# A change to a kernel

A Trainium2 kernel in Tile. Each change is traced through the code before it is run; then its result is given, and at the end why.

## The inputs

From the reference program:

~~~python
D_MODEL = 1024
BATCH = 1
SEQ = 2048
DEPTH = 1
CTX_LEN = 256
GRID_W = 64
W_CONV = D_MODEL
W_LRU = D_MODEL
LRU_BLOCKS = 8
LRU_BW = W_LRU // LRU_BLOCKS
CONV_A_WIDTH = 3
CONV_B_WIDTH = 4
LRU_C = 8.0
RMS_EPS = 1e-6
PROJ_WIDTHS = (W_CONV, W_CONV, W_CONV, W_CONV, W_LRU, W_LRU, D_MODEL, D_MODEL)
SPLIT_POINTS = tuple(int(v) for v in np.cumsum(PROJ_WIDTHS)[:-1])
D_IN = int(sum(PROJ_WIDTHS))
kernel_name = "hybrid_shortconv_rglru_dit_block"
_drawn_inputs = setup_inputs
def setup_inputs(seed: int = 0) -> dict:
    key = jax.random.key(seed)
    ks = jax.random.split(key, 20)
    f32 = jnp.float32
    nrm = lambda k, shape, s: jax.random.normal(k, shape, f32) * s
    x = nrm(ks[0], (BATCH, SEQ, D_MODEL), 1.0)
    c = nrm(ks[1], (BATCH, D_MODEL), 1.0)
    ctx = nrm(ks[2], (BATCH, CTX_LEN, D_MODEL), 1.0)
    c_ctx = nrm(ks[3], (D_MODEL,), 1.0)
    w_ada = nrm(ks[4], (DEPTH, D_MODEL, 3 * D_MODEL), D_MODEL ** -0.5)
    b_ada = nrm(ks[5], (DEPTH, 3 * D_MODEL), 0.02)
    norm_g = 1.0 + nrm(ks[6], (DEPTH, D_MODEL), 0.05)
    w_in = nrm(ks[7], (DEPTH, D_MODEL, D_IN), D_MODEL ** -0.5)
    conv3_w = nrm(ks[8], (DEPTH, CONV_A_WIDTH, W_CONV), CONV_A_WIDTH ** -0.5)
    conv4_w = nrm(ks[9], (DEPTH, CONV_B_WIDTH, W_LRU), CONV_B_WIDTH ** -0.5)
    conv4_b = nrm(ks[10], (DEPTH, W_LRU), 0.02)
    lru_wr = nrm(ks[11], (DEPTH, 2, LRU_BLOCKS, LRU_BW, LRU_BW), LRU_BW ** -0.5)
    lru_br = nrm(ks[12], (DEPTH, 2, W_LRU), 0.02)
    lru_wi = nrm(ks[13], (DEPTH, 2, LRU_BLOCKS, LRU_BW, LRU_BW), LRU_BW ** -0.5)
    lru_bi = nrm(ks[14], (DEPTH, 2, W_LRU), 0.02)
    a_pow = jax.random.uniform(ks[15], (DEPTH, 2, W_LRU), f32, 0.9, 0.999)
    base = a_pow ** (1.0 / LRU_C)
    lru_lambda = jnp.log(base) - jnp.log1p(-base)
    w_out_a = nrm(ks[16], (DEPTH, W_CONV, D_MODEL), W_CONV ** -0.5)
    w_out_b = nrm(ks[17], (DEPTH, W_LRU, D_MODEL), W_LRU ** -0.5)
    w_o = nrm(ks[18], (DEPTH, D_MODEL, D_MODEL), D_MODEL ** -0.5)
    final_g = 1.0 + nrm(ks[19], (D_MODEL,), 0.05)
    return {"x": x, "c": c, "ctx": ctx, "c_ctx": c_ctx, "w_ada": w_ada, "b_ada": b_ada,
            "norm_g": norm_g, "w_in": w_in, "conv3_w": conv3_w, "conv4_w": conv4_w,
            "conv4_b": conv4_b, "lru_wr": lru_wr, "lru_br": lru_br, "lru_wi": lru_wi,
            "lru_bi": lru_bi, "lru_lambda": lru_lambda, "w_out_a": w_out_a,
            "w_out_b": w_out_b, "w_o": w_o, "final_g": final_g}
def setup_inputs(seed=0):
    import zlib
    import numpy as np
    out = dict(_drawn_inputs(seed))
    spreads = {}
    factors = {'ctx': 10.762, 'lru_br': 26.868, 'lru_bi': 8.0}
    for name, (base, spread) in spreads.items():
        noise = np.random.default_rng([zlib.crc32(name.encode()), seed]).standard_normal(out[name].shape)
        drawn = base * np.exp(spread * noise) if base else spread * noise
        out[name] = __import__('jax').numpy.asarray(drawn.astype(out[name].dtype))
    for name, factor in factors.items():
        out[name] = (out[name] * factor).astype(out[name].dtype)
    return out
~~~

## The kernel

This version passes the check below. Lines that stand in the diff are not repeated here, as marked.

~~~python
from contextlib import ExitStack
import concourse.bass as bass
import concourse.tile as tile
from concourse import mybir
from concourse._compat import with_exitstack
F32 = mybir.dt.float32
F32R = mybir.dt.float32r
AF = mybir.ActivationFunctionType
ALU = mybir.AluOpType
PSUM = bass.MemoryType.PSUM
P = 128
D = 1024
K = D // P
SEQ = 2048
CTX = 256
T = 512
NT = SEQ // T
ROW = 64
EPS = 1e-6
PARAMS = (("g", K), ("bada", 3 * K), ("w3", 3 * K), ("w4", 4 * K), ("b4", K), ("br", 2 * K),
# ... lines 21 to 27 stand in the diff
    def load(dst, src):
        nc.sync.dma_start(out=dst, in_=src)
    def stt(o, a, s, b, op0, op1, **kw):
        dve.scalar_tensor_tensor(o, a, s, b, op0=op0, op1=op1, **kw)
    M, AD, SU = ALU.mult, ALU.add, ALU.subtract
    ps = ctx.enter_context(tc.tile_pool(name="ps", bufs=6, space=PSUM))
    bd = ctx.enter_context(tc.tile_pool(name="bd", bufs=2, space=PSUM))
    cst = ctx.enter_context(tc.tile_pool(name="cst", bufs=1))
    big = ctx.enter_context(tc.tile_pool(name="big", bufs=4))
    wp = ctx.enter_context(tc.tile_pool(name="wp", bufs=2))
    def acc(name):
        return ps.tile([P, T], F32, tag="acc", name=name)
    h_dram = tc.dram_tile([2, P, K, T], F32, name="h_dram")
    pk_dram = tc.dram_tile([K, 2, P, 3, T], F32, name="pk_dram")
    yl_dram = tc.dram_tile([K, NT, P, T], F32, name="yl_dram")
    pa_dram = tc.dram_tile([K, NT, P, T], F32, name="pa_dram")
# ... lines 44 to 49 stand in the diff
        o += n
    def col(nme, j):
        return pv[nme][:, j:j + 1]
    ones = cst.tile([P, P], F32, name="ones")
    dve.memset(ones, 1.0)
    epsd = cst.tile([P, 1], F32, name="epsd")
    dve.memset(epsd, EPS)
    sc = cst.tile([P, K, 2], F32, name="sc")
    A(sc[:, :, 0], pv["c"], AF.Sigmoid)
    A(sc[:, :, 1], pv["cc"], AF.Sigmoid)
    dve.tensor_mul(sc[:, :, 0], sc[:, :, 0], pv["c"])
    dve.tensor_mul(sc[:, :, 1], sc[:, :, 1], pv["cc"])
    ns = cst.tile([P, 2 * K], F32, name="ns")
    hs = cst.tile([P, 2 * K], F32, name="hs")
# ... lines 64 to 87 stand in the diff
            order += [win[4 * K + c], win[2 * K + c], win[c], win[K + c], win[3 * K + c]]
        order += [win[6 * K + d] for d in range(K)]
        order += [woa[d] for d in range(K)]
    for hf in range(2):
        order += [win[5 * K + c] for c in range(K)]
# ... lines 93 to 100 stand in the diff
        for a, b in ((wh, xh), (wl, xh), (wh, xl)):
# ... lines 102 to 125 stand in the diff
    def bcast_sum(src):
        a = acc("ss")
        n = src.shape[-1]
        pe.matmul(a[:, :n], ones, src, start=True, stop=True)
        return a[:, :n]
    def pq(tag, name, dt=F32R):
# ... lines 132 to 158 stand in the diff
        q = s0.tile([P, 2 * K], F32, name="q")
        stt(t0, lam, -1.0, lam, M, ALU.max)
        A(t0, t0, AF.Exp, scale=-1.0)
        dve.tensor_scalar(q, t0, 2.0, None, op0=AD)
        dve.reciprocal(q, q)
        dve.tensor_mul(q, q, t0)
        dve.tensor_mul(t0, q, q)
        dve.memset(t1, 1.0 / 19)
        for j in range(17, 0, -2):
            dve.tensor_mul(t1, t1, t0)
            dve.tensor_scalar(t1, t1, 1.0 / j, None, op0=AD)
        dve.tensor_mul(t1, t1, q)
        dve.tensor_scalar(q, lam, -1.0, 0.0, op0=M, op1=ALU.max)
# ... lines 172 to 323 stand in the diff
                        dve.tensor_copy(st[:, c, 0:1], pk[:, 2, T - 1:T])
                        if half == 1:
                            for tt in (1, 0):
                                pk = S[tt]
                                init = st[:, c, 1:2] if tt else S[1][:, 1, 0:1]
                                scan(pk[:, 1, ::-1], pk[:, 0, ::-1], pk[:, 1, ::-1], init)
# ... lines 330 to 512 stand in the diff
    import concourse.tile as _tile
    from concourse import mybir as _mybir
    from concourse.bass_utils import run_bass_kernel_spmd as _run
    g = {k: _np.asarray(v) for k, v in inputs.items()}
    def cols(v):
        return v.reshape(-1, P).T
    def blocks(w):
        return w.reshape(K, P, -1, P).transpose(2, 1, 0, 3)
    par = _np.concatenate([cols(v) for v in (
# ... lines 522 to 531 stand in the diff
        "wgate": wa[:, 2 * D:].T.reshape(K, P, D),
        "crow": g["c"].reshape(1, D),
        "win": blocks(g["w_in"][0]),
        "woa": blocks(g["w_out_a"][0]),
        "wob": blocks(g["w_out_b"][0]),
        "wo": blocks(g["w_o"][0]),
        "lru": lw.transpose(2, 3, 0, 1, 4).reshape(K, P, 4, P),
    }
    feed = {k: _np.ascontiguousarray(v) for k, v in feed.items()}
    nc = _bacc.Bacc("TRN2", target_bir_lowering=False, num_devices=1)
    args = [nc.dram_tensor(k, v.shape, _mybir.dt.from_np(v.dtype), kind="ExternalInput").ap()
            for k, v in feed.items()]
    o = nc.dram_tensor("outT", (K, P, SEQ), F32, kind="ExternalOutput").ap()
    with _tile.TileContext(nc) as tc:
        trunk(tc, *args, o)
    r = _run(nc, [feed], core_ids=[0])
    y = r.results[0]["outT"]
    return _np.ascontiguousarray(y.reshape(D, SEQ).T).reshape(1, SEQ, D)
~~~

## The check

Each version is built for the chip and then run in the instruction-level simulator with its race detector on. The run must end, and the outputs must be finite and agree with the reference within bounds. A version can fail by a data race, a semaphore race, a deadlock, NaN or inf, wrong values, a read of memory that it has not written, or a refusal by the build. The simulator fills memory that was never written with NaN and refuses most reads of bytes that still belong to an earlier tile. Tile gives a tile its slot at its first write; tiles of one tag take their slots in the order in which the code first writes them, while other ready work may be reordered; a deadlock over slots is found when the kernel is built.

## Change 1, to the kernel above

~~~diff
--- before.py
+++ after.py
@@ -21,7 +21,7 @@
           ("bi", 2 * K), ("lam", 2 * K), ("fg", K), ("c", K), ("cc", K))
 NPAR = sum(n for _, n in PARAMS)
 @with_exitstack
-def trunk(ctx: ExitStack, tc: tile.TileContext, par, xT, ctxT, wada, wgate, crow, win, woa, wob, wo, lru, out):
+def trunk(ctx: ExitStack, tc: tile.TileContext, par, eye2, xT, ctxT, wada, wgate, crow, win, woa, wob, wo, lru, out):
     nc = tc.nc
     act, dve, pe = nc.scalar, nc.vector, nc.tensor
     A = act.activation
@@ -44,6 +44,8 @@
     ctx.enter_context(tc.manual_schedule())
     pr = cst.tile([P, NPAR], F32, name="pr")
     load(pr, par)
+    eye = cst.tile([2, 2], F32, name="eye")
+    load(eye, eye2)
     pv, o = {}, 0
     for nme, n in PARAMS:
         pv[nme] = pr[:, o:o + n]
@@ -64,24 +66,6 @@
     st = cst.tile([P, K, 2], F32, name="st")
     ab = cst.tile([P, 2, 2, K], F32, name="ab")
     gate = cst.tile([P, K], F32, name="gate")
-    class Stream:
-        def __init__(self, srcs):
-            self.srcs, self.raw, self.hl = srcs, {}, {}
-        def fetch(self, i):
-            if i < len(self.srcs) and i not in self.raw:
-                r = wp.tile([P, K, P], F32, tag="wr", name=f"wr{i}")
-                load(r, self.srcs[i])
-                self.raw[i] = r
-        def split(self, i):
-            if i >= len(self.srcs):
-                return
-            self.fetch(i)
-            hi = wp.tile([P, K, P], F32R, tag="wh", name=f"wh{i}")
-            lo = wp.tile([P, K, P], F32R, tag="wl", name=f"wl{i}")
-            A(hi, self.raw[i], AF.Copy)
-            dve.tensor_sub(lo, self.raw[i], hi)
-            self.hl[i] = (hi, lo)
-            self.fetch(i + 1)
     order = []
     for hf in range(2):
         for c in range(K):
@@ -93,8 +77,24 @@
         order += [win[7 * K + d] for d in range(K)]
         order += [wob[d] for d in range(K)]
         order += [wo[d] for d in range(K)]
-    ws = Stream(order)
-    pos = [0]
+    raws, parts, special = {}, {}, {}
+    def fetch(i):
+        if i < len(order) and i not in raws:
+            raws[i] = wp.tile([P, K, P], F32, tag="wr", name=f"wr{i}")
+            load(raws[i], order[i])
+    def split(i):
+        if i >= len(order):
+            return
+        fetch(i)
+        if i in special:
+            hi, lo = special[i]()
+        else:
+            hi = wp.tile([P, K, P], F32R, tag="wh", name=f"wh{i}")
+            lo = wp.tile([P, K, P], F32R, tag="wl", name=f"wl{i}")
+        A(hi, raws[i], AF.Copy)
+        dve.tensor_sub(lo, raws[i], hi)
+        parts[i] = (hi, lo)
+        fetch(i + 1)
     def gemm(dst, w, x):
         (wh, wl), (xh, xl) = w, x
         n = 0
@@ -102,24 +102,13 @@
             for k in range(K):
                 pe.matmul(dst, a[:, k, :], b[:, k, :], start=n == 0, stop=n == 3 * K - 1)
                 n += 1
-    def block(x, after, mid=None, pre=None):
-        i = pos[0]
-        pos[0] += 1
-        w = ws.hl.pop(i)
-        if pre:
-            pre(ws.raw[i])
-        for t in range(2):
-            a = acc(f"a{i}_{t}")
-            gemm(a, w, x[t])
-            if t == 0:
-                ws.split(i + 1)
-            if mid:
-                mid(t)
-            after(t, a)
-        ws.raw.pop(i)
+    def unit(i, t, x):
+        a = acc(f"a{i}_{t}")
+        gemm(a, parts[i], x[t])
+        return a
     def rsq(dst, ss, tmp):
-        A(dst, ss, AF.Sqrt, bias=epsd, scale=1.0 / D)
-        dve.reciprocal(dst, dst)
+        A(dst, ss, AF.Ln, bias=epsd, scale=1.0 / D)
+        A(dst, dst, AF.Exp, scale=-0.5)
         stt(tmp, dst, -0.5 / D, dst, M, M)
         stt(tmp, ss, D * EPS, tmp, AD, M)
         stt(dst, tmp, 1.5, dst, AD, M)
@@ -132,27 +121,35 @@
         return big.tile([P, K, T], dt, tag=tag, name=name)
     def pair(tag, name):
         return [(pq(tag, f"{name}{t}h"), pq(tag, f"{name}{t}l")) for t in range(2)]
-    def mod(x, k, v=0):
-        dve.tensor_scalar(x, x, ab[:, v, 0, k:k + 1], ab[:, v, 1, k:k + 1], op0=M, op1=AD)
+    lag = []
+    def flush():
+        while lag:
+            lag.pop(0)()
     def put(dst, k, x):
-        A(dst[0][:, k, :], x, AF.Copy)
-        dve.tensor_sub(dst[1][:, k, :], x, dst[0][:, k, :])
+        hi, lo = dst[0][:, k, :], dst[1][:, k, :]
+        A(hi, x, AF.Copy)
+        lag.append(lambda: dve.tensor_sub(lo, x, hi))
+    def put_h(dst, k, x):
+        hi, lo = dst[0][:, k, :], dst[1][:, k, :]
+        b = ab[:, 0, 1, k:k + 1]
+        A(hi, x, AF.Identity, bias=b)
+        lag.append(lambda: stt(lo, x, b, hi, AD, SU))
+    def mod(x, rs, k, v=0):
+        stt(x, x, ab[:, v, 0, k:k + 1], rs, M, M)
     hT = pair("P", "hA")
     cxs = ExitStack()
     cx = cxs.enter_context(tc.tile_pool(name="cx", bufs=1))
     with tc.tile_pool(name="s0", bufs=1) as s0:
         xs = [pq("Q", f"xs{t}", F32) for t in range(2)]
-        load(xs[0], xT[0])
+        hc = cx.tile([P, K, CTX], F32, name="hc")
         wcs = {}
         def wload(m):
-            wcs[m] = s0.tile([P, K, 2, 2 * P], F32, tag="wc", name=f"wc{m}", bufs=2)
+            wcs[m] = s0.tile([P, K, 4 * P], F32, tag="wc", name=f"wc{m}", bufs=2)
             load(wcs[m], wada[m])
         wload(0)
         wload(1)
-        hc = cx.tile([P, K, CTX], F32, name="hc")
+        load(xs[0], xT[0])
         load(hc, ctxT)
-        load(xs[1], xT[1])
-        ws.fetch(0)
         lam = pv["lam"]
         t0 = s0.tile([P, 2 * K], F32, name="t0")
         t1 = s0.tile([P, 2 * K], F32, name="t1")
@@ -172,152 +169,179 @@
         stt(t1, t1, 2.0, q, M, AD)
         dve.tensor_scalar(ns, t1, -8.0, None, op0=M)
         dve.tensor_scalar(hs, t1, 4.0, None, op0=M)
-        sq = s0.tile([P, T], F32, name="sq")
-        tm = s0.tile([P, T], F32, name="tm")
-        def norm(x, n, name):
-            s = s0.tile([P, T], F32, tag="ssum", name=f"ssum{name}", bufs=2)[:, :n]
+        rss = {}
+        def sums(x, n, key):
+            s = rss[key] = s0.tile([P, n], F32, name=f"rs{key}")
             A(s, x[:, 0, :], AF.Square)
             for k in range(1, K):
-                A(sq[:, :n], x[:, k, :], AF.Square)
-                dve.tensor_add(s, s, sq[:, :n])
-            rsq(s, bcast_sum(s), tm[:, :n])
+                sq = s0.tile([P, T], F32, tag="sq", name="sq", bufs=2)[:, :n]
+                A(sq, x[:, k, :], AF.Square)
+                dve.tensor_add(s, s, sq)
+        def rs_of(key, n):
+            rsq(rss[key], bcast_sum(rss[key]), s0.tile([P, T], F32, tag="sq", name="tm", bufs=2)[:, :n])
+        mods = acc("mods")
+        mv = mods[:, :32].rearrange("p (m a j v) -> p m a j v", m=4, a=2, j=2)
+        rows = {}
+        def matvec(m):
+            r = acc(f"row{m}")[:2, :]
             for k in range(K):
-                dve.tensor_mul(x[:, k, :], x[:, k, :], s)
-        norm(xs[0], T, 0)
-        mods = acc("mods")
-        mv = mods[:, :4 * 2 * 2 * 2].rearrange("p (m a j v) -> p m a j v", m=4, a=2, j=2)
-        for m in range(4):
-            if m >= 2:
-                wload(m)
+                pe.matmul(r, sc[:, k, :], wcs[m][:, k, :], start=k == 0, stop=k == K - 1)
+            rows[m] = s0.tile([2, 4 * P], F32, tag="rows", name=f"rows{m}", bufs=2)
+            A(rows[m], r, AF.Copy)
+        def turn(m):
             for a in range(2):
                 for j in range(2):
-                    for k in range(K):
-                        pe.matmul(mv[:, m, a, j, :], wcs[m][:, k, a, j * P:(j + 1) * P], sc[:, k, :],
-                                  start=k == 0, stop=k == K - 1)
-        norm(hc, CTX, 2)
-        norm(xs[1], T, 1)
-        for v in range(2):
-            for j in range(2):
-                s_, b_ = ab[:, v, 0, j::2], ab[:, v, 1, j::2]
-                dve.tensor_add(s_, mv[:, :, 0, j, v], pv["bada"][:, K + j:2 * K:2])
-                stt(s_, s_, 1.0, pv["g"][:, j::2], AD, M)
-                dve.tensor_add(b_, mv[:, :, 1, j, v], pv["bada"][:, j:K:2])
-        ws.split(0)
+                    q_ = (2 * a + j) * P
+                    pe.matmul(mv[:, m, a, j, :], rows[m][:, q_:q_ + P], eye, start=True, stop=True)
+            k = 2 * m
+            for v in range(2):
+                s_, b_ = ab[:, v, 0, k:k + 2], ab[:, v, 1, k:k + 2]
+                dve.tensor_add(s_, mv[:, m, 0, :, v], pv["bada"][:, K + k:K + k + 2])
+                dve.tensor_add(b_, mv[:, m, 1, :, v], pv["bada"][:, k:k + 2])
+                stt(s_, s_, 1.0, pv["g"][:, k:k + 2], AD, M)
+        def hbuild(t, m):
+            for k in (2 * m, 2 * m + 1):
+                mod(xs[t][:, k, :], rss[t], k)
+                put_h(hT[t], k, xs[t][:, k, :])
+        matvec(0)
+        matvec(1)
+        wload(2)
+        wload(3)
+        fetch(0)
+        load(xs[1], xT[1])
+        fetch(1)
+        sums(xs[0], T, 0)
+        rs_of(0, T)
+        turn(0)
+        hbuild(0, 0)
+        sums(hc, CTX, 2)
+        rs_of(2, CTX)
+        matvec(2)
+        turn(1)
+        hbuild(0, 1)
+        matvec(3)
+        turn(2)
+        hbuild(0, 2)
+        split(0)
+        turn(3)
+        hbuild(0, 3)
+        flush()
+        load(h_dram[0], xs[0])
+        sums(xs[1], T, 1)
+        first = [unit(0, 0, hT)]
+        split(1)
+        first.append(unit(1, 0, hT))
+        rs_of(1, T)
+        for m in range(4):
+            hbuild(1, m)
+        flush()
+        load(h_dram[1], xs[1])
         for k in range(K):
-            mod(hc[:, k, :], k, 1)
-        for t in range(2):
-            for k in range(K):
-                mod(xs[t][:, k, :], k)
-                put(hT[t], k, xs[t][:, k, :])
-            load(h_dram[t], xs[t])
+            mod(hc[:, k, :], rss[2], k, 1)
+            dve.tensor_scalar(hc[:, k, :], hc[:, k, :], ab[:, 1, 1, k:k + 1], None, op0=AD)
     for half in range(2):
+        base = half * 7 * K
         ya = pair("Q", f"ya{half}")
         with tc.tile_pool(name=f"lp{half}", bufs=1) as lp:
             def lt(tag, bufs=1, shape=(P, T), dt=F32):
                 return lp.tile(list(shape), dt, tag=tag, name=tag, bufs=bufs)
-            for c in range(K):
-                wr = lt("br", 1, (P, 4, P))
-                load(wr, lru[c])
-                bh = lt("bh", 1, (P, 4, P), F32R)
-                bl = lt("bl", 1, (P, 4, P), F32R)
-                A(bh, wr, AF.Copy)
-                dve.tensor_sub(bl, wr, bh)
+            def scan(o, a, u, init):
+                dve.tensor_tensor_scan(o, a, u, init, op0=M, op1=AD)
+            wrs = {}
+            def bd_fetch(c):
+                if c < K:
+                    wrs[c] = lt("br", 1, (P, 4, P))
+                    load(wrs[c], lru[c])
+            bd_fetch(0)
+            def step(c):
                 S = {}
-                def conv4(a, xc, n, r):
+                i0 = base + 5 * c
+                def bd_split():
+                    S["bw"] = lt("bh", 1, (P, 4, P), F32R), lt("bl", 1, (P, 4, P), F32R)
+                    A(S["bw"][0], wrs[c], AF.Copy)
+                    dve.tensor_sub(S["bw"][1], wrs[c], S["bw"][0])
+                    bd_fetch(c + 1)
+                def conv4(a, xc, r):
                     A(xc, a, AF.Identity, scale=col("w4", 2 * K + c), bias=col("b4", c))
                     av = a.rearrange("p (g r) -> p g r", r=r)
                     xv = xc.rearrange("p (g r) -> p g r", r=r)
                     stt(xv[:, :, 2:], av[:, :, :r - 2], col("w4", c), xv[:, :, 2:], M, AD)
                     stt(xv[:, :, 1:], av[:, :, :r - 1], col("w4", K + c), xv[:, :, 1:], M, AD)
                     stt(xv[:, :, :r - 1], av[:, :, 1:], col("w4", 3 * K + c), xv[:, :, :r - 1], M, AD)
-                def split_x(xc, n):
-                    xh, xl = lt("xh", 1, dt=F32R), lt("xl", 1, dt=F32R)
-                    A(xh[:, :n], xc, AF.Copy)
-                    dve.tensor_sub(xl[:, :n], xc, xh[:, :n])
-                    return xh[:, :n], xl[:, :n]
-                def bdmm(dst, g, x):
-                    for n, (w, v) in enumerate(((bh, x[0]), (bl, x[0]), (bh, x[1]))):
-                        pe.matmul(dst, w[:, g, :], v, start=n == 0, stop=n == 2)
-                def gates(t, d, g, n=T):
-                    r, i, a = S[t, d]
-                    for j, (dst, b) in enumerate(((r, "br"), (i, "bi"))):
-                        A(dst, g[j], AF.Sigmoid, bias=col(b, d * K + c))
-                def decay(t, dirs=(0, 1)):
-                    for d in dirs:
-                        r, i, a = S[t, d]
-                        A(a, r, AF.Exp, scale=ns[:, d * K + c:d * K + c + 1])
-                        A(r, r, AF.Tanh, scale=hs[:, d * K + c:d * K + c + 1])
-                    for d in dirs:
-                        A(S[t, d][0], S[t, d][0], AF.Sqrt)
-                def drive(t, xc):
-                    for d in range(2):
-                        r, i, a = S[t, d]
-                        dve.tensor_mul(i, i, xc)
-                        stt(r, a, 1.0, r, AD, M)
-                        dve.tensor_mul(i, i, r)
+                def split_x(xc):
+                    n = xc.shape[-1]
+                    xh, xl = lt("xh", 1, dt=F32R)[:, :n], lt("xl", 1, dt=F32R)[:, :n]
+                    A(xh, xc, AF.Copy)
+                    dve.tensor_sub(xl, xc, xh)
+                    S["x"] = (xh, xl)
                 def alloc_gates(t, n=T):
                     pk = lt("pk", 2, (P, 3, T))
                     S[t, 0] = [lt(x)[:, :n] for x in ("rf", "if", "af")]
                     S[t, 1] = [lt("rb")[:, :n], pk[:, 1, :n], pk[:, 0, :n]]
                     S[t] = pk
-                def scan(o, a, u, init):
-                    dve.tensor_tensor_scan(o, a, u, init, op0=M, op1=AD)
-                def bdpair(t, d, x, n=T):
-                    g = []
+                def bdmm(t, d, n=T):
+                    (bh, bl), (xh, xl) = S["bw"], S["x"]
+                    S["g"] = g = []
+                    p_ = bd.tile([P, T], F32, tag="bd", name="bdp") if n < T else None
                     for j in range(2):
-                        p_ = bd.tile([P, T], F32, tag="bd", name="bdp")[:, :n]
-                        bdmm(p_, 2 * d + j, x)
-                        g.append(p_)
-                    gates(t, d, g, n)
-                if half == 0:
-                    def pre(raw):
-                        a = acc("ac")[:, :CTX]
-                        for k in range(K):
-                            pe.matmul(a, raw[:, k, :], hc[:, k, :], start=k == 0, stop=k == K - 1)
-                        xc = lt("xc", 2)[:, :CTX]
-                        conv4(a, xc, CTX, CTX)
-                        S["cx"] = (xc, split_x(xc, CTX))
-                else:
-                    pre = None
-                def mid_l(t):
-                    if half == 0 and t == 0:
-                        xc, x = S["cx"]
-                        alloc_gates("c", CTX)
-                        for d in range(2):
-                            bdpair("c", d, x, CTX)
-                        decay("c")
-                        drive("c", xc)
-                        pk = S["c"]
-                        r, i, a = S["c", 0]
-                        scan(pk[:, 2, :CTX], a, i, 0.0)
-                        dve.tensor_copy(st[:, c, 0:1], pk[:, 2, CTX - 1:CTX])
-                        r, i, a = S["c", 1]
-                        scan(i[:, ::-1], a[:, ::-1], i[:, ::-1], 0.0)
-                        dve.tensor_copy(st[:, c, 1:2], i[:, 0:1])
-                def aft_l(t, a):
-                    xc = lt("xc", 2)
-                    conv4(a, xc, T, ROW)
-                    S["xc", t] = xc
-                    if t == 0:
-                        S["x"] = split_x(xc, T)
-                block(hT, aft_l, mid_l, pre)
-                def mid_g(t):
-                    if t == 0:
-                        alloc_gates(0)
-                    bdpair(0, t, S["x"])
-                    if t == 1:
-                        S["x"] = split_x(S["xc", 1], T)
-                        decay(0)
-                def aft_g(t, a):
+                        if n < T:
+                            q_ = p_[:, j * n:(j + 1) * n]
+                        else:
+                            q_ = bd.tile([P, T], F32, tag="bd", name="bdp")
+                        for m, (w, v) in enumerate(((bh, xh), (bl, xh), (bh, xl))):
+                            pe.matmul(q_, w[:, 2 * d + j, :], v, start=m == 0, stop=m == 2)
+                        g.append(q_)
+                def sig(t, d):
+                    for q_, dst, b in zip(S["g"], S[t, d], ("br", "bi")):
+                        A(dst, q_, AF.Sigmoid, bias=col(b, d * K + c))
+                def decay(t):
+                    for d in range(2):
+                        r, i, a = S[t, d]
+                        A(a, r, AF.Exp, scale=ns[:, d * K + c:d * K + c + 1])
+                        A(r, r, AF.Tanh, scale=hs[:, d * K + c:d * K + c + 1])
+                    for d in range(2):
+                        A(S[t, d][0], S[t, d][0], AF.Sqrt)
+                def drive(t, xc, d):
+                    r, i, a = S[t, d]
+                    dve.tensor_mul(i, i, xc)
+                    stt(r, a, 1.0, r, AD, M)
+                    dve.tensor_mul(i, i, r)
+                def cx_gemm():
+                    a = acc("ac")[:, :CTX]
+                    for k in range(K):
+                        pe.matmul(a, raws[i0][:, k, :], hc[:, k, :], start=k == 0, stop=k == K - 1)
+                    S["xcc"] = lt("xc", 2)[:, :CTX]
+                    conv4(a, S["xcc"], CTX)
+                    split_x(S["xcc"])
+                def cx_bd():
+                    alloc_gates("c", CTX)
+                    for d in range(2):
+                        bdmm("c", d, CTX)
+                        sig("c", d)
+                def cx_scan():
+                    decay("c")
+                    pk = S["c"]
+                    drive("c", S["xcc"], 0)
+                    r, i, a = S["c", 0]
+                    scan(pk[:, 2, :CTX], a, i, 0.0)
+                    dve.tensor_copy(st[:, c, 0:1], pk[:, 2, CTX - 1:CTX])
+                    drive("c", S["xcc"], 1)
+                    r, i, a = S["c", 1]
+                    scan(i[:, ::-1], a[:, ::-1], i[:, ::-1], 0.0)
+                    dve.tensor_copy(st[:, c, 1:2], i[:, 0:1])
+                def conv_x(t, a):
+                    S["xc", t] = lt("xc", 2)
+                    conv4(a, S["xc", t], ROW)
+                def gc(t, a):
                     S["gc", t] = lt("gc", 2)
                     A(S["gc", t], a, AF.Copy)
-                block(hT, aft_g, mid_g)
-                def finish(t):
+                def scans(t):
                     pk = S[t]
-                    drive(t, S["xc", t])
+                    drive(t, S["xc", t], 0)
                     r, i, a = S[t, 0]
                     init = st[:, c, 0:1] if t == 0 else S[0][:, 2, T - 1:T]
                     scan(pk[:, 2, :], a, i, init)
+                    drive(t, S["xc", t], 1)
                     if half == 0:
                         load(pk_dram[c, t], pk)
                     if t == 1:
@@ -330,183 +354,337 @@
                                 dve.tensor_add(pk[:, 2, :], pk[:, 2, :], pk[:, 1, :])
                                 load(yl_dram[c, 2 + tt], pk[:, 2, :])
                             dve.tensor_copy(st[:, c, 1:2], S[0][:, 1, 0:1])
-                def conv3(t):
+                def conv3(t, a):
                     cv = S["gc", t]
-                    y = lt("cn", 2)
+                    dve.tensor_mul(cv, a, cv)
+                    y = S["y", t] = lt("cn", 2)
                     dve.tensor_scalar(y, cv, col("w3", K + c), None, op0=M)
                     cv_, yv = (z.rearrange("p (g r) -> p g r", r=ROW) for z in (cv, y))
                     stt(yv[:, :, 1:], cv_[:, :, :ROW - 1], col("w3", c), yv[:, :, 1:], M, AD)
                     stt(yv[:, :, :ROW - 1], cv_[:, :, 1:], col("w3", 2 * K + c), yv[:, :, :ROW - 1], M, AD)
-                    S["y", t] = y
-                def mid_v(t):
-                    if t == 0:
-                        alloc_gates(1)
-                    bdpair(1, t, S["x"])
-                def aft_v(t, a):
-                    dve.tensor_mul(S["gc", t], a, S["gc", t])
-                    conv3(t)
-                    if t == 0:
-                        finish(0)
-                    else:
-                        decay(1)
-                block(hT, aft_v, mid_v)
-                def aft_b(t, a):
+                def gb(t, a):
                     dve.tensor_mul(S["y", t], S["y", t], a)
-                    if t == 0:
-                        finish(1)
-                block(hT, aft_b)
-                def aft_z(t, a):
+                def za(t, a):
                     sg = lt("sg", 2)
                     A(sg, a, AF.Sigmoid)
                     dve.tensor_mul(sg, sg, a)
                     dve.tensor_mul(S["y", t], S["y", t], sg)
+                    flush()
                     put(ya[t], c, S["y", t])
-                block(hT, aft_z)
+                if half == 0 and c == 0:
+                    bd_split()
+                    conv_x(0, first[0])
+                    gc(0, first[1])
+                    cx_gemm()
+                    a = unit(i0, 1, hT)
+                    split(i0 + 2)
+                    cx_bd()
+                    conv_x(1, a)
+                    cx_scan()
+                    a = unit(i0 + 1, 1, hT)
+                    split(i0 + 3)
+                    gc(1, a)
+                    split_x(S["xc", 0])
+                    alloc_gates(0)
+                    a = unit(i0 + 2, 0, hT)
+                    bdmm(0, 0)
+                    sig(0, 0)
+                    bdmm(0, 1)
+                    sig(0, 1)
+                    decay(0)
+                    split_x(S["xc", 1])
+                    conv3(0, a)
+                    scans(0)
+                else:
+                    if half == 0:
+                        cx_gemm()
+                    a = unit(i0, 0, hT)
+                    bd_split()
+                    if half == 0:
+                        cx_bd()
+                    conv_x(0, a)
+                    if half == 0:
+                        cx_scan()
+                    split_x(S["xc", 0])
+                    flush()
+                    a = unit(i0, 1, hT)
+                    split(i0 + 2)
+                    conv_x(1, a)
+                    a = unit(i0 + 1, 0, hT)
+                    gc(0, a)
+                    alloc_gates(0)
+                    bdmm(0, 0)
+                    sig(0, 0)
+                    a = unit(i0 + 1, 1, hT)
+                    bdmm(0, 1)
+                    split(i0 + 3)
+                    gc(1, a)
+                    sig(0, 1)
+                    split_x(S["xc", 1])
+                    decay(0)
+                    a = unit(i0 + 2, 0, hT)
+                    conv3(0, a)
+                    scans(0)
+                a = unit(i0 + 2, 1, hT)
+                alloc_gates(1)
+                bdmm(1, 0)
+                split(i0 + 4)
+                sig(1, 0)
+                conv3(1, a)
+                a = unit(i0 + 3, 0, hT)
+                bdmm(1, 1)
+                sig(1, 1)
+                decay(1)
+                gb(0, a)
+                a = unit(i0 + 3, 1, hT)
+                split(i0 + 5)
+                gb(1, a)
+                scans(1)
+                a = unit(i0 + 4, 0, hT)
+                za(0, a)
+                a = unit(i0 + 4, 1, hT)
+                split(i0 + 6)
+                za(1, a)
+            for c in range(K):
+                step(c)
+            flush()
         if half == 0:
             cxs.close()
         with tc.tile_pool(name=f"op{half}", bufs=1) as op:
-            sgs = {}
-            rst = {}
-            def aft_m(d):
-                def f(t, a):
-                    if half == 0:
-                        n = 2 * d + t
-                        tt, k = 2 + n // K, n % K
-                        xp = op.tile([P, T], F32, tag="xp", name="xp", bufs=3)
-                        load(xp, xT[tt, :, k, :])
-                        if k == 0:
-                            rst[tt] = op.tile([P, T], F32, tag=f"ss{tt}", name=f"ss{tt}")
-                            A(rst[tt], xp, AF.Square)
+            sgs, rst, xps = {}, {}, {}
+            def xfetch(n):
+                if half == 0 and n < 16:
+                    xps[n] = op.tile([P, 2, T], F32, tag="xp", name=f"xp{n}", bufs=3)
+                    load(xps[n], xT[2 + n % 8 // 4, :, 2 * (n % 4):2 * (n % 4) + 2, :])
+            xfetch(0)
+            xfetch(1)
+            i0 = base + 5 * K
+            for n in range(2 * K):
+                d, t = n // 2, n % 2
+                a = unit(i0 + d, t, hT)
+                if t:
+                    split(i0 + d + 2)
+                s = sgs[d, t] = op.tile([P, T], F32, tag="sm", name="sm", bufs=16)
+                A(s, a, AF.Sigmoid)
+                if half == 0 and n < 8:
+                    tt, x = 2 + n // 4, xps.pop(n)
+                    if n % 4 == 0:
+                        rst[tt] = op.tile([P, T], F32, tag=f"ss{tt}", name=f"ss{tt}")
+                    for j in range(2):
+                        if n % 4 == 0 and j == 0:
+                            A(rst[tt], x[:, 0, :], AF.Square)
                         else:
-                            A(xp, xp, AF.Square)
-                            dve.tensor_add(rst[tt], rst[tt], xp)
-                    s = op.tile([P, T], F32, tag="sm", name="sm", bufs=16)
-                    A(s, a, AF.Sigmoid)
-                    sgs[d, t] = s
-                return f
-            for d in range(K):
-                block(hT, aft_m(d))
+                            A(x[:, j, :], x[:, j, :], AF.Square)
+                            dve.tensor_add(rst[tt], rst[tt], x[:, j, :])
+                    xfetch(n + 2)
+                if half == 0 and n in (8, 10):
+                    tt = 2 + (n - 8) // 2
+                    rsq(rst[tt], bcast_sum(rst[tt]), op.tile([P, T], F32, tag="tm", name="tm2"))
             if half == 0:
                 hN = pair("P", "hB")
-                tm2 = op.tile([P, T], F32, tag="xp", name="tm2", bufs=3)
-                for tt in (2, 3):
-                    rsq(rst[tt], bcast_sum(rst[tt]), tm2)
-            def aft_o(d):
-                def f(t, a):
-                    s = sgs[d, t]
-                    dve.tensor_mul(s, s, a)
-                    load(pa_dram[d, 2 * half + t], s)
-                    if half == 0:
-                        n = 2 * d + t
-                        tt, k = n // K, n % K
-                        xp = op.tile([P, T], F32, tag="xp", name="xp2", bufs=3)
-                        load(xp, xT[2 + tt, :, k, :])
-                        dve.tensor_mul(xp, xp, rst[2 + tt])
-                        mod(xp, k)
-                        put(hN[tt], k, xp)
-                return f
-            for d in range(K):
-                block(ya, aft_o(d))
+            i0 = base + 6 * K
+            for n in range(2 * K):
+                d, t = n // 2, n % 2
+                a = unit(i0 + d, t, ya)
+                if t:
+                    split(i0 + d + 2)
+                s = sgs[d, t]
+                dve.tensor_mul(s, s, a)
+                load(pa_dram[d, 2 * half + t], s)
+                if half == 0 and n < 8:
+                    x, tt = xps.pop(8 + n), n // 4
+                    for j in range(2):
+                        k = 2 * (n % 4) + j
+                        mod(x[:, j, :], rst[2 + tt], k)
+                        put_h(hN[tt], k, x[:, j, :])
+                    flush()
+                    xfetch(n + 10)
         if half == 0:
             hT = hN
+    bp = ctx.enter_context(tc.tile_pool(name="bp", bufs=1))
+    tail = []
+    def w4(name):
+        return bp.tile([P, 2, T], F32, tag="w4", name=name, bufs=8)
+    def tmp(name):
+        return bp.tile([P, T], F32, tag="tp", name=name, bufs=7)
+    lds, ldq = [], []
     for half in (1, 0):
-        with tc.tile_pool(name=f"bp{half}", bufs=1) as bp:
-            yb = pair("Q" if half else "P", f"yb{half}")
-            def w4(name):
-                return bp.tile([P, 2, T], F32, tag="w4", name=name, bufs=8)
-            def ld(src, d):
-                x = bp.tile([P, 2, T], F32, tag="ld", name="ld", bufs=2)
-                load(x, src)
-                return x
-            def tmp(name):
-                return bp.tile([P, T], F32, tag="tp", name=name, bufs=4)
-            def halfsrc(dr, d):
-                return dr[d, 2 * half:2 * half + 2].rearrange("t p n -> p t n")
+        h2 = slice(2 * half, 2 * half + 2)
+        lds += [yl_dram[d, h2].rearrange("t p n -> p t n") for d in range(K)]
+        lds += [pa_dram[d, h2].rearrange("t p n -> p t n") for d in range(K)]
+        if half == 1:
+            lds += [xT[h2, :, d, :].rearrange("t p n -> p t n") for d in range(K)]
+        else:
+            lds += [xT[t, :, 2 * j:2 * j + 2, :] for t in (1, 0) for j in range(4)]
+    def ld_fetch():
+        if lds:
+            x = bp.tile([P, 2, T], F32, tag="ld", name="ld", bufs=2)
+            load(x, lds.pop(0))
+            ldq.append(x)
+    def ld():
+        x = ldq.pop(0)
+        ld_fetch()
+        return x
+    def norm_out(zt, ss, n, dsts):
+        rsq(ss, bcast_sum(ss), tmp("tm3")[:, :n])
+        out_jobs = []
+        for d in range(K):
+            def job(d=d):
+                z = zt(d)
+                stt(z, z, col("fg", d), ss, M, M)
+                if dsts(d):
+                    load(*dsts(d))
+            out_jobs.append(job)
+        return out_jobs
+    for half in (1, 0):
+        base = 14 * K + (1 - half) * 4 * K
+        yb = pair("Q" if half else "P", f"yb{half}")
+        if half == 1:
+            ld_fetch()
+            cb = w4("cb")
+            cv = cb.rearrange("p t n -> p (t n)")
+            sb = w4("sb")
+            sv = sb.rearrange("p t n -> p (t n)")
+            load(cv, crow.broadcast_to([P, D]))
+            A(sv, cv, AF.Sigmoid)
+            dve.tensor_mul(cv, cv, sv)
+        for c in range(K):
             if half == 1:
-                cb = w4("cb")
-                cv = cb.rearrange("p t n -> p (t n)")
-                sb = w4("sb")
-                sv = sb.rearrange("p t n -> p (t n)")
-                load(cv, crow.broadcast_to([P, D]))
-                A(sv, cv, AF.Sigmoid)
-                dve.tensor_mul(cv, cv, sv)
-            def aft_zb(c):
-                yl = ld(halfsrc(yl_dram, c), c)
-                if half == 1:
-                    wg = w4("wg").rearrange("p t n -> p (t n)")
-                    load(wg, wgate[c])
-                def f(t, a):
-                    s = tmp("sz")
-                    A(s, a, AF.Sigmoid)
-                    dve.tensor_mul(s, s, a)
-                    dve.tensor_mul(s, s, yl[:, t, :])
-                    put(yb[t], c, s)
-                    if half == 1 and t == 0:
-                        stt(wg, wg, 1.0, cv, M, M, accum_out=gate[:, c:c + 1])
-                return f
-            for c in range(K):
-                block(hT, aft_zb(c))
+                wg = w4("wg").rearrange("p t n -> p (t n)")
+                load(wg, wgate[c])
+            yl = ld()
+            for t in range(2):
+                a = unit(base + c, t, hT)
+                if t:
+                    split(base + c + 2)
+                flush()
+                s = tmp("sz")
+                A(s, a, AF.Sigmoid)
+                dve.tensor_mul(s, s, a)
+                dve.tensor_mul(s, s, yl[:, t, :])
+                put(yb[t], c, s)
+                if half == 1 and t == 0:
+                    stt(wg, wg, 1.0, cv, M, M, accum_out=gate[:, c:c + 1])
+                if tail:
+                    tail.pop(0)()
+        flush()
+        while tail:
+            tail.pop(0)()
+        if half == 1:
+            dve.tensor_add(gate, gate, pv["bada"][:, 2 * K:])
+        sgs, pks = {}, {}
+        def pk_fetch(n):
+            if half == 1 and n < 2 * K:
+                pks[n] = [tmp("pk") for _ in range(3)]
+                for j in range(3):
+                    load(pks[n][j], pk_dram[n // 2, 1 - n % 2, :, j, :])
+        pk_fetch(0)
+        i0 = base + K
+        for n in range(2 * K):
+            d, t = n // 2, n % 2
+            if t == 0:
+                sgs[d] = w4("smb")
+            a = unit(i0 + d, t, hT)
+            if t:
+                split(i0 + d + 2)
+            A(sgs[d][:, t, :], a, AF.Sigmoid)
             if half == 1:
-                dve.tensor_add(gate, gate, pv["bada"][:, 2 * K:])
-            sgs = {}
-            def aft_mb(d):
-                s = sgs[d] = w4("smb")
-                def f(t, a):
-                    A(s[:, t, :], a, AF.Sigmoid)
-                    if half == 1:
-                        pk = bp.tile([P, 3, T], F32, tag="pk", name="pkb", bufs=1)
-                        load(pk, pk_dram[d, 1 - t])
-                        init = st[:, d, 1:2]
-                        dve.tensor_tensor_scan(pk[:, 1, ::-1], pk[:, 0, ::-1], pk[:, 1, ::-1], init,
-                                               op0=M, op1=AD)
-                        dve.tensor_copy(st[:, d, 1:2], pk[:, 1, 0:1])
-                        dve.tensor_add(pk[:, 2, :], pk[:, 2, :], pk[:, 1, :])
-                        load(yl_dram[d, 1 - t], pk[:, 2, :])
-                return f
+                pk_fetch(n + 1)
+                ab_, ub, hf = pks.pop(n)
+                dve.tensor_tensor_scan(ub[:, ::-1], ab_[:, ::-1], ub[:, ::-1], st[:, d, 1:2], op0=M, op1=AD)
+                dve.tensor_copy(st[:, d, 1:2], ub[:, 0:1])
+                dve.tensor_add(hf, hf, ub)
+                load(yl_dram[d, 1 - t], hf)
+        mg = pair("P" if half else "Q", f"mg{half}")
+        i0 = base + 2 * K
+        for d in range(K):
+            pa = ld()
+            for t in range(2):
+                a = unit(i0 + d, t, yb)
+                if t:
+                    split(i0 + d + 2)
+                flush()
+                s = tmp("mgt")
+                dve.tensor_mul(s, sgs[d][:, t, :], a)
+                dve.tensor_add(s, s, pa[:, t, :])
+                put(mg[t], d, s)
+        flush()
+        i0 = base + 3 * K
+        zs = {}
+        if half == 1:
+            hT = pair("Q", "hC")
+            hxs = {}
+            def hx_fetch(n):
+                if n < 2 * K:
+                    hxs[n] = tmp("hx")
+                    load(hxs[n], h_dram[n // K, :, n % K, :])
+            ssq = [tmp(f"ssq{t}") for t in range(2)]
+            hx_fetch(0)
+            hx_fetch(1)
             for d in range(K):
-                block(hT, aft_mb(d))
-            mg = pair("P" if half else "Q", f"mg{half}")
-            def aft_ob(d):
-                pa = ld(halfsrc(pa_dram, d), d)
-                def f(t, a):
-                    s = tmp("mgt")
-                    dve.tensor_mul(s, sgs[d][:, t, :], a)
-                    dve.tensor_add(s, s, pa[:, t, :])
-                    put(mg[t], d, s)
-                return f
-            for d in range(K):
-                block(yb, aft_ob(d))
-            if half == 1:
-                hT = pair("Q", "hC")
-            zs = {}
-            sqp = bp.tile([P, 3, T], F32, tag="pk", name="sqp", bufs=1)
-            ssq = [sqp[:, t, :] for t in range(2)]
-            def aft_wo(d):
-                xt = ld(xT[2 * half:2 * half + 2, :, d, :].rearrange("t p n -> p t n"), d)
+                xt = ld()
                 z = zs[d] = w4("z")
-                def f(t, a):
+                for t in range(2):
+                    n = 2 * d + t
+                    a = unit(i0 + d, t, mg)
+                    if t:
+                        split(i0 + d + 2)
                     stt(z[:, t, :], a, gate[:, d:d + 1], xt[:, t, :], M, AD)
+                    flush()
+                    hx = hxs.pop(n)
+                    put_h(hT[n // K], n % K, hx)
+                    hx_fetch(n + 2)
                     if d == 0:
                         A(ssq[t], z[:, t, :], AF.Square)
                     else:
                         s = tmp("sqt")
                         A(s, z[:, t, :], AF.Square)
                         dve.tensor_add(ssq[t], ssq[t], s)
-                    if half == 1:
-                        n = 2 * d + t
-                        hx = tmp("hx")
-                        load(hx, h_dram[n // K, :, n % K, :])
-                        put(hT[n // K], n % K, hx)
-                return f
-            for d in range(K):
-                block(mg, aft_wo(d))
-            tm3 = tmp("tm3")
-            for t in range(2):
-                rsq(ssq[t], bcast_sum(ssq[t]), tm3)
-            for d in range(K):
-                for t in range(2):
-                    stt(zs[d][:, t, :], zs[d][:, t, :], col("fg", d), ssq[t], M, M)
-                load(out[d, :, 2 * half * T:(2 * half + 2) * T].rearrange("p (t n) -> p t n", t=2), zs[d])
+            flush()
+            def start(t, zs=zs, ssq=ssq):
+                tail.extend(norm_out(
+                    lambda d: zs[d][:, t, :], ssq[t], T,
+                    lambda d: (out[d, :, (2 + t) * T:(3 + t) * T], zs[d][:, t, :])))
+            tail.append(lambda: (start(0), start(1)))
+        else:
+            for j in range(K):
+                def dest(j=j):
+                    if "w" not in zs:
+                        zs["w"] = [pq("P", f"wo{n}") for n in range(4)]
+                    q_ = slice((j % 4) * P, (j % 4 + 1) * P)
+                    return [zs["w"][2 * h + j // 4][:, :, q_] for h in range(2)]
+                if j >= 2:
+                    special[i0 + j] = dest
+            for t, n0, n in ((1, 0, T), (0, 0, T // 2), (0, T // 2, T // 2)):
+                ss = tmp("ss")[:, :n]
+                sl = slice(n0, n0 + n)
+                for d in range(K):
+                    if n0 == 0 and d % 2 == 0:
+                        zs[t, d // 2] = w4("z")
+                        zs["x", t, d // 2] = ld()
+                    z, xt = zs[t, d // 2][:, d % 2, sl], zs["x", t, d // 2][:, d % 2, sl]
+                    a = acc("ao")[:, :n]
+                    gemm(a, parts[i0 + d], [v[:, :, sl] for v in mg[t]])
+                    if t:
+                        split(i0 + d + 2)
+                    stt(z, a, gate[:, d:d + 1], xt, M, AD)
+                    if d == 0:
+                        A(ss, z, AF.Square)
+                    else:
+                        s = tmp("sqt")[:, :n]
+                        A(s, z, AF.Square)
+                        dve.tensor_add(ss, ss, s)
+                    if tail:
+                        tail.pop(0)()
+                def begin(t=t, n0=n0, n=n, ss=ss, sl=sl):
+                    tail.extend(norm_out(
+                        lambda d: zs[t, d // 2][:, d % 2, sl], ss, n,
+                        lambda d: d % 2 and (
+                            out[d - 1:d + 1, :, t * T + n0:t * T + n0 + n].rearrange("d p n -> p d n"),
+                            zs[t, d // 2][:, :, sl])))
+                tail.append(begin)
+            while tail:
+                tail.pop(0)()
 def kernel(**inputs):
     import numpy as _np
     import concourse.bacc as _bacc
@@ -522,10 +700,11 @@
         g["norm_g"], g["b_ada"], g["conv3_w"], g["conv4_w"], g["conv4_b"], g["lru_br"], g["lru_bi"],
         g["lru_lambda"], g["final_g"], g["c"], g["c_ctx"])], axis=1)
     wa = g["w_ada"][0]
-    ss = wa[:, :2 * D].reshape(K, P, 2, 4, 2 * P)[:, :, ::-1].transpose(3, 1, 0, 2, 4)
+    ss = wa[:, :2 * D].reshape(K, P, 2, 4, 2 * P)[:, :, ::-1].transpose(3, 1, 0, 2, 4).reshape(4, P, K, 4 * P)
     lw = _np.stack([g["lru_wr"][0], g["lru_wi"][0]], axis=1)
     feed = {
         "par": par,
+        "eye2": _np.eye(2, dtype=_np.float32),
         "xT": g["x"][0].reshape(NT, T, K, P).transpose(0, 3, 2, 1),
         "ctxT": g["ctx"][0].reshape(CTX, K, P).transpose(2, 1, 0),
         "wada": ss,
~~~

### Trace

1. Hunks in order.
   - New input `eye2` goes to `eye` [2,2] in `cst`.
   - `Stream` and `block` become `fetch`/`split`/`unit` (tags wr, wh, wl, 2 slots each; PSUM tag acc, 6).
   - `rsq` uses Ln and Exp.
   - `put` defers its subtraction to `lag`, and `put_h` and a new `mod` appear.
   - Setup: `wc` becomes [P,K,512], with `matvec`, `turn`, `rows`, `sums` and `first`.
   - LRU step: explicit order of units, `bd_split`, and a context pair that shares one bd bank.
   - op pool: xp becomes [P,2,T], 3 slots.
   - Tail: one `bp` pool with w4 8, tp 7 and ld 2 slots; a queue `lds`; deferred `tail` jobs; `special` weight homes in tag P; a last phase in three passes.
   - Host: reshape of wada, and the feed entry `eye2`.

2. Host and argument order. The feed order is par, eye2, xT, ..., and the signature is `par, eye2, xT`. Block m of wada reshapes (a, 2P) into 4P with scale first, so column `(2 * a + j) * P` matches `mv[:, m, a, j, :]`. `b_` takes a=1 with bada from 0, the shift. Closed.

3. Does `turn` break its PSUM bank? lhsT is [2,128] and rhs is [2,2], giving [128,2]. Every group is one matmul with start, in its own columns. The Trainium skill's PSUM page says the start flag clears bits and not data, so finished columns survive. The context gates put two 256-column groups in one bd bank, the second begun after the first has stopped; this closes the same way.

4. `rsq`: Ln of ss/D + eps, then Exp with scale -0.5, is the reciprocal root, refined by the existing step. The argument is positive because of EPS. `mod` multiplies x, scale and rs, and `put_h` adds the bias: hi = x+b, lo = (x+b)-hi. `h_dram` holds x before the bias, and the later `put_h(hT..., hx)` adds it. `hc` gets its bias from a separate tensor_scalar. Closed.

5. `lag` closures bind hi, lo and x locally, and a flush stands before each loop's data is consumed. In `hbuild(0, 3)`, `flush()` precedes `unit(0, 0, hT)`. For `za`, each flush drains the earlier put, and the step loop ends in `flush()`. Closed.

6. Raw weights: `split(1)` calls `fetch(2)` while `cx_gemm` still has to read `raws[0]`, with two wr slots. Is that a cycle? At worst the wr2 load waits for cx_gemm. That is PE work needing raw0, hc and one acc slot. The live acc tiles are a0_0 and a1_0, so a slot is there. hc comes from DVE work ahead of `bd_split`, whose ACT copy waits for the lru load behind wr2 on the sync queue. cx_gemm does not need that copy. For c=1, wr7 at worst waits for cx_gemm on raw5, which again needs no later load. With each engine keeping its own order, no cycle forms.

7. Space in the tail phase. big: tags P and Q, 4 slots of 16384 each, 131072. wp: 6 x 4096 = 24576. bp: w4 32768, tp 14336, ld 8192, sum 55296. Together 210944. cst: pr 168 x 4 = 672, ones 512, ab 128, sc, ns, hs and st 64 each, gate 32, eye and epsd at most 32 each: 1664. Total 212608 against about 212,800. It fits by about 200 bytes. In the LRU phase lp holds 6+4+4+12+8+4+4+4 = 46 KiB and cx 8 KiB, which makes the same 54 KiB. Closed. PSUM is 6 + 2 = 8 banks.

8. `special` homes: `zs["w"]` takes four P slots. Its first write is in `split(i0 + 2)` at t=1, d=0 of the last phase, after yb0 (tag P) was last read in the third loop. mg0 is in Q. Parts of j=0 and 1 stay in the two wh/wl slots, and j=2..7 use slices at `(j % 4) * P`, with hi and lo in different tiles. Closed.

9. Other prefetches. xp: two in flight, and `xfetch(n + 2)` follows the reads of n, 3 slots. pk: 3 + 3 tiles of tp's 7. hx: two, plus two ssq and sqt, gives at most 6. Each fits.

10. The ld queue, 2 slots. In the zb, ob and wo loops of half 1, `ld()` pops one and fetches the next, and the popped tile dies before the following `ld()`. Does that hold in the last phase? The passes are `((1, 0, T), (0, 0, T // 2), (0, T // 2, T // 2))`, and ld is called only under `if n0 == 0 and d % 2 == 0`. The third pass, n0=256, reads `zs["x", t, d // 2][:, d % 2, sl]` from the tiles of the second.
    - Pass t=1: X0..X3, each dead after two d's. X3's `ld()` fetches A0.
    - Pass (0,0), d=0: pops A0 and fetches A1. Both slots are full once X3 is gone.
    - d=2: pops A1, and `ld_fetch` loads A2. Its slot must come from A0 or A1. A0 is read again by the third pass at d=0 and 1, A1 at d=2 and 3. Neither is released by the reads of d=0..3 here.
    - d=4: `stt(z, a, gate[:, d:d + 1], xt, M, AD)` reads A2.

11. Can anything break that wait? The A2 load waits for the third pass's stt at d=0 and 1 on DVE. Those stand behind the second pass's d=4 stt on DVE, which waits for A2. The code runs under `tc.manual_schedule()`, so DVE's order is taken as written, and its queue is strict FIFO by the Trainium skill's TensorE page. Four tiles A0..A3 need to live together in two slots. The cycle is A2 load, third-pass stt, second-pass stt at d=4, A2 load. No data or timing alters it.

12. z tiles for comparison: w4 has 8 slots, t=1 and t=0 take 4 each, and half 1's z tiles are drained by `tail` before the smb tiles. That side closes.

13. Forecast: setup, LRU and half 1 show no fault. In the final output phase the ld tag is asked for a third live tile while both holders are still owed reads later on the same engine. The slot deadlock should be reported at build, on every schedule that keeps DVE's written order.

Verdict before the run: it deadlocks (chance of passing: 10 in 100).

### Result

The version deadlocked.

~~~text
DeadlockException: Deadlock detected!
Tile xc_556 (needed by I-557, InstActivation from kernel.py::265) is waiting for a slot of tag 'xc' (without tag= or offset=, a tile's tag is its name) of pool 'lp0' (bufs=2); all of that tag's slots are held by xc_477, xc_493.
If the tiles on a line above must be live at the same time, raise bufs= for their tag or give some of them another tag.
  line 724, in kernel: with _tile.TileContext(nc) as tc:
~~~

## Trying a fix

The message names tag `xc` of `lp0`, two slots. In step c=0 of half 0, `conv_x(0, first[0])` takes one and `cx_gemm` takes the other for `S["xcc"]`: presumably xc_477 and xc_493. The first is owed to `scans(0)`, the second to both drives in `cx_scan`. The change's early branch calls `conv_x(1, a)` before `cx_scan()`, so its Identity activation, likely I-557, wants a third slot, while the decay that the drives need stands behind it on the scalar engine. The other branch has these calls in the safe order. Moving `cx_scan()` first frees a slot without spending space. Steps 10 and 11 hold too: the last pass keeps four `ld` tiles in two slots. Fetching them again for that pass cures this within the remaining 200 bytes or so.

~~~diff
--- before.py
+++ after.py
@@ -380,6 +380,6 @@
                     split(i0 + 2)
                     cx_bd()
+                    cx_scan()
                     conv_x(1, a)
-                    cx_scan()
                     a = unit(i0 + 1, 1, hT)
                     split(i0 + 3)
@@ -516,5 +516,5 @@
             lds += [xT[h2, :, d, :].rearrange("t p n -> p t n") for d in range(K)]
         else:
-            lds += [xT[t, :, 2 * j:2 * j + 2, :] for t in (1, 0) for j in range(4)]
+            lds += [xT[t, :, 2 * j:2 * j + 2, :] for t in (1, 0, 0) for j in range(4)]
     def ld_fetch():
         if lds:
@@ -660,6 +660,7 @@
                 sl = slice(n0, n0 + n)
                 for d in range(K):
-                    if n0 == 0 and d % 2 == 0:
-                        zs[t, d // 2] = w4("z")
+                    if d % 2 == 0:
+                        if n0 == 0:
+                            zs[t, d // 2] = w4("z")
                         zs["x", t, d // 2] = ld()
                     z, xt = zs[t, d // 2][:, d % 2, sl], zs["x", t, d // 2][:, d % 2, sl]
~~~

With `cx_scan()` first, `S["xcc"]` is dead when the third `xc` tile is written. Half 0 of the tail now queues 8 + 8 + 12 loads and pops as many; each `ld` tile dies after at most two values of c or d, so two slots suffice and no space is added. The new risk is small: one `acc` tile stays live over `cx_scan()`, with six slots. The first deadlock may still hide an untested count, space or value fault in the later phases. Chance of passing: 77 in 100.

The patched version passed the check.

The run confirms that both edits together leave no slot deadlock and keep the values right; it was a run of the check, not on a chip. Neither hunk was tested alone, so the `ld` hunk is not proven necessary by a run. The patch cures the fault. It gives up issuing `conv_x(1, a)` ahead of `cx_scan()` in the c == 0 branch, and adds four loads in the last pass, of which only half the columns are read.

## Why change 1 failed

The deciding rule, one slot per live tile of a tag, comes from the message: a new tile's first write must wait for the reads that free a slot, so those reads must not themselves wait for that write or for work queued behind it. Before the change `mid_l(0)` finished the context scan before `aft_l(0)` and `aft_l(1)` wrote their `xc` tiles, so two slots were enough.

The same rule decides tag `ld`. Before the change each `ld` tile was read by both t of one block and was then dead. No run showed that second deadlock by itself.

On a chip. The build stops while the instructions are being ordered, so no program exists and nothing reaches a chip.

The trace in hindsight. The outcome was forecast from another cause than the one reported: step 10 decided it on tag `ld`, while the message names `xc`.

Step 13 is false: "setup, LRU and half 1 show no fault". The LRU opening needs three `xc` tiles in two slots. Step 7 counted the bytes of `lp` but never the live tiles of `xc`, and step 6, which followed the raw weights and their waits through that branch, did not count them either. The space sums recount correctly, 212608 bytes with about 200 left.

The `ld` count of steps 10 and 11 holds against the code. Its own deadlock was not run: the first build stopped earlier, and the patched version no longer has it. The pass of the patched version bears out that the rest of the tail, as step 12 and the counts of step 9 say, has no slot cycle.

To carry over. When a change writes out an explicit order under `tc.manual_schedule()`, count the live tiles of each tag through every branch, a special first iteration included. Where a tile must wait for a slot, check that the reads that free it do not themselves wait, on any engine, for that tile's first write or for work queued behind it.
